# A change to a kernel

A Trainium2 kernel in Tile. Each change is traced through the code before it is run; then its result is given, and at the end why.

## The inputs

From the reference program:

~~~python
D_MODEL = 1024
BATCH = 1
SEQ = 1024
DEPTH = 1
GRID_W = 64
HEAD_DIM = 64
N_Q_HEADS = 8
N_KV_HEADS = 2
GQA_GROUP = N_Q_HEADS // N_KV_HEADS
ATTN_WIDTH = N_Q_HEADS * HEAD_DIM
KV_WIDTH = N_KV_HEADS * HEAD_DIM
Q_BLOCK = 128
AXIAL_DIM = HEAD_DIM // 2
ROPE_THETA = 10000.0
CHUNK = 128
N_GROUPS = 8
GMLP_WIDTH = 512
GROUP_DIM = GMLP_WIDTH // N_GROUPS
N_BRANCHES = 2
EPS = 1e-6
IN_SIZES = (ATTN_WIDTH, KV_WIDTH, KV_WIDTH, ATTN_WIDTH,
            GMLP_WIDTH, GMLP_WIDTH, GMLP_WIDTH, N_BRANCHES * D_MODEL)
IN_WIDTH = sum(IN_SIZES)
IN_SPLITS = tuple(int(s) for s in np.cumsum(IN_SIZES)[:-1])
kernel_name = "hybrid_gqa_axialrope_gmlp_gated_merge"
_drawn_inputs = setup_inputs
def setup_inputs(seed: int = 0) -> dict:
    key = jax.random.key(seed)
    ks = jax.random.split(key, 16)
    L = DEPTH
    nrm = lambda k, shape, fan: jax.random.normal(k, shape, jnp.float32) * (fan ** -0.5)
    return {
        "x": jax.random.normal(ks[0], (BATCH, SEQ, D_MODEL), jnp.float32),
        "norm_gain": 1.0 + 0.05 * jax.random.normal(ks[1], (L, D_MODEL), jnp.float32),
        "w_in": nrm(ks[2], (L, D_MODEL, IN_WIDTH), D_MODEL),
        "q_gain": 1.0 + 0.05 * jax.random.normal(ks[3], (L, HEAD_DIM), jnp.float32),
        "k_gain": 1.0 + 0.05 * jax.random.normal(ks[4], (L, HEAD_DIM), jnp.float32),
        "w_proj_attn": nrm(ks[5], (L, ATTN_WIDTH, D_MODEL), ATTN_WIDTH),
        "ln_v_gain": 1.0 + 0.05 * jax.random.normal(ks[6], (L, GMLP_WIDTH), jnp.float32),
        "ln_v_bias": 0.02 * jax.random.normal(ks[7], (L, GMLP_WIDTH), jnp.float32),
        "w_spatial": nrm(ks[8], (L, N_GROUPS, CHUNK, CHUNK), CHUNK),
        "b_spatial": 1.0 + 0.05 * jax.random.normal(ks[9], (L, N_GROUPS, CHUNK), jnp.float32),
        "w_proj_gmlp": nrm(ks[10], (L, GMLP_WIDTH, D_MODEL), GMLP_WIDTH),
        "b_merge": 0.02 * jax.random.normal(ks[11], (L, N_BRANCHES, D_MODEL), jnp.float32),
        "w_out": nrm(ks[12], (L, D_MODEL, D_MODEL), D_MODEL),
        "final_gain": 1.0 + 0.05 * jax.random.normal(ks[13], (D_MODEL,), jnp.float32),
    }
def setup_inputs(seed=0):
    import zlib
    import numpy as np
    out = dict(_drawn_inputs(seed))
    spreads = {}
    factors = {'q_gain': 8.0,
     'k_gain': 8.0,
     'w_proj_attn': 3.203,
     'ln_v_gain': 5.473,
     'ln_v_bias': 29.435,
     'b_spatial': 5.721,
     'b_merge': 8.0}
    for name, (base, spread) in spreads.items():
        noise = np.random.default_rng([zlib.crc32(name.encode()), seed]).standard_normal(out[name].shape)
        drawn = base * np.exp(spread * noise) if base else spread * noise
        out[name] = __import__('jax').numpy.asarray(drawn.astype(out[name].dtype))
    for name, factor in factors.items():
        out[name] = (out[name] * factor).astype(out[name].dtype)
    return out
~~~

## The kernel

This version passes the check below. Parts that the changes do not touch are left out, as marked.

~~~python
import math
from contextlib import ExitStack
import concourse.bass as bass
import concourse.tile as tile
from concourse import mybir
from concourse.masks import make_identity
from concourse._compat import with_exitstack
F32 = mybir.dt.float32
F32R = mybir.dt.float32r
F16 = mybir.dt.float16
AF = mybir.ActivationFunctionType
ALU = mybir.AluOpType
AX = mybir.AxisListType
P = 128
NT = 8
D = 1024
# ... lines 17 to 20 left out
W_VIN, W_Q, W_KV, W_TR, W_PROJ, W_OUT = 0, 4, 8, 10, 38, 46
C_GAIN, C_BM, C_LNG, C_LNB, C_BSP, C_QG, C_QGS, C_KG, C_KGS, C_COS, C_SIN, C_END = (
    0, 8, 24, 28, 32, 544, 608, 672, 736, 800, 1312, 1824)
@with_exitstack
def hybrid_block_kernel(
# ... lines 26 to 28 left out
    xT: bass.AP,
    wall: bass.AP,
    cst: bass.AP,
    fgr: bass.AP,
    wsp: bass.AP,
    out: bass.AP,
):
    nc = tc.nc
    act, dve, pool, pe = nc.scalar, nc.vector, nc.gpsimd, nc.tensor
    sb = ctx.enter_context(tc.tile_pool(name="sb", bufs=1))
    ps = ctx.enter_context(tc.tile_pool(name="ps", bufs=1, space=bass.MemoryType.PSUM))
# ... lines 40 to 52 stand in the diff
        return sb.tile([P, n], F32, tag=f"sm{n}", bufs=8 if n == 1 else 3, name=name)
    def const(shape, name, dt=F32):
        return sb.tile(shape, dt, tag=name, bufs=1, name=name)
    def ps_s(name):
        return ps.tile([P, 1024], F32, tag="S", bufs=3, name=name)
    def ps_o(name):
        return ps.tile([P, 512], F32, tag="o", bufs=1, name=name)
    def ps_z(name):
        return ps.tile([P, 512], F32, tag="z", bufs=1, name=name)
    def ps_oz(i, name):
        return (ps_z if i % 2 else ps_o)(name)
    def H(h):
        return slice(512 * h, 512 * h + 512)
    def C(c):
        return slice(128 * c, 128 * c + 128)
    def heads(ap):
        return ap.rearrange("p (h d) -> p h d", d=64)
    mhalf = const([P, 16], "mhalf")
# ... lines 71 to 75 left out
    cs = const([P, C_BSP], "cs")
    gain = cs[:, C_GAIN:C_GAIN + 8]
    ident = t2("ident")[:, 0:P]
    make_identity(nc, ident)
    identr = const([P, P], "identr", F32R)
    dve.tensor_copy(identr, ident)
    ones = t2("ones")[:, 0:P]
# ... lines 83 to 90 left out
    def split(hi, lo, raw, eng, eng_lo=dve):
        hi_part(eng, hi, raw)
        eng_lo.tensor_tensor(out=lo, in0=raw, in1=hi if hi.dtype == F16 else hi.bitcast(F32), op=ALU.subtract)
    def load_w(i, half, tag="wraw", bufs=4):
        raw = sb.tile([P, 512], F32, tag=tag, bufs=bufs, name=f"wraw{i}{half}")
        nc.sync.dma_start(out=raw, in_=wall[i, :, H(half)])
        return raw
    def stream_w(i, half, eng=pool, eng_lo=dve):
        raw = load_w(i, half)
        hi = sb.tile([P, 512], F32R, tag="wh", bufs=3, name=f"wh{i}{half}")
        lo = sb.tile([P, 512], F32R, tag="wl", bufs=3, name=f"wl{i}{half}")
        split(hi, lo, raw, eng, eng_lo)
        return hi, lo
    def power_rstd(dst, ssq, n, inv):
        dve.tensor_scalar(out=dst, in0=ssq, scalar1=inv, scalar2=EPS, op0=ALU.mult, op1=ALU.add)
        pool.tensor_tensor(out=dst, in0=dst, in1=mhalf[:, 0:n], op=ALU.pow)
# ... lines 107 to 119 stand in the diff
            if dt == 0 and i == 0:
                nc.scalar.dma_start(out=cs, in_=cst[:, 0:C_BSP])
            if dt == 0 and i != 1:
                first_w(i // 2)
        for r in cuts:
# ... lines 125 to 164 stand in the diff
        for j in range(2):
            dt = 2 * i + j
            if dt == 0:
# ... lines 168 to 174 stand in the diff
            elif j == 0:
                wh, wl = stream_w(W_KV + i // 2, i % 2, act)
# ... lines 177 to 198 stand in the diff
        src = kvb[b].rearrange("p (t e) -> p t e", e=256)
# ... lines 200 to 206 stand in the diff
        pt = ps_oz(len(nscale), f"us{name}")
        for i in range(n):
            pe.matmul(pt[:, 0:1], mscale.broadcast_to([P, P]), ss[:, i:i + 1], start=(i == 0), stop=(i == n - 1))
        sc = sb.tile([P, 2], F32, tag=tag, bufs=bufs, name=f"sc{name}")
        act.copy(sc[:, 1:2], pt[:, 0:1])
        pool.tensor_scalar(out=sc[:, 1:2], in0=sc[:, 1:2], scalar1=1.0, scalar2=1e-30, op0=ALU.mult, op1=ALU.add)
        pool.tensor_tensor(out=sc[:, 0:1], in0=sc[:, 1:2], in1=mhalf[:, 0:1], op=ALU.pow)
        pool.tensor_tensor(out=sc[:, 1:2], in0=sc[:, 1:2], in1=sc[:, 0:1], op=ALU.mult)
        pool.tensor_scalar(out=sc[:, 1:2], in0=sc[:, 1:2], scalar1=gsc[:, 1:2], scalar2=1.0, op0=ALU.mult, op1=ALU.mult)
        return sc
# ... lines 217 to 300 stand in the diff
        act.activation(t, t, AF.Tanh, scale=2.0 * GELU_C * 0.044715)
        dve.scalar_tensor_tensor(out=t, in0=t, scalar=1.0, in1=w, op0=ALU.add, op1=ALU.mult)
    def v_post(c, g):
        st = small(f"st{c}", 6)
        dve.bn_stats(st, g)
        mv = small(f"mv{c}", 2)
        dve.bn_aggr(mv, st)
        rs = small(f"rs{c}")
        power_rstd(rs, mv[:, 1:2], 1, 1.0)
        dve.tensor_scalar(out=g, in0=g, scalar1=mv[:, 0:1], scalar2=rs, op0=ALU.subtract, op1=ALU.mult)
        vh = sb.tile([P, 512], F32R, tag="wh", bufs=3, name=f"vh{c}")
        vl = sb.tile([P, 512], F32R, tag="wl", bufs=3, name=f"vl{c}")
        split(vh, vl, g, act)
        return vh, vl
    def spatial(c, vhl):
        vh, vl = vhl
        pt = ps_s(f"sp{c}")
# ... lines 318 to 321 left out
        for g2 in range(2):
            rows = slice(64 * g2, 64 * g2 + 64)
# ... lines 324 to 352 left out
    def q_post(g, qst):
# ... lines 354 to 357 left out
        for k in range(2):
            tt = 2 * g + k
            qs = t4("og", f"qs{tt}", F32R).rearrange("p (h d) -> p h d", d=128)
            act.copy(qs[:, :, 0:64], q4[:, k])
            dve.tensor_tensor(out=qs[:, :, 64:128], in0=q4[:, k], in1=qs[:, :, 0:64].bitcast(F32), op=ALU.subtract)
            full = ps_s(f"qtp{tt}") if QTP[g] == "s" else None
            for hh in range(2):
                if full is not None:
                    pt = full[:, H(hh)]
                else:
                    pt = {"o": ps_o, "z": ps_z, "S": ps_s}[QTP[g][hh]](f"qtp{tt}{hh}")
                for h in range(4):
                    pe.transpose(pt[:, C(h)].bitcast(F32R), qs[:, 4 * hh + h, :], identr)
                for i in range(2):
# ... lines 372 to 388 stand in the diff
    tabq = [tq[:, H(i)] for i in range(2)]
    nc.sync.dma_start(out=rtk[:, 0, :], in_=cst[:, C_COS:C_END])
    gq = t2("gq")
    nc.sync.dma_start(out=gq[:, 0:256], in_=cst[:, C_QG:C_QG + 256])
    dve.tensor_scalar(out=gq[:, 0:128], in0=gq[:, 0:128], scalar1=0.125, scalar2=None, op0=ALU.mult)
    for tab, o in (((rtk[:, 1, H(0)], rtk[:, 1, H(1)]), 128), (tabq, 0)):
        for half in range(2):
            dve.tensor_tensor(
                out=heads(tab[half]), in0=heads(rtk[:, 0, H(half)]),
                in1=gq[:, None, o + 64 * half:o + 64 * half + 64].broadcast_to([P, 8, 64]),
# ... lines 399 to 412 stand in the diff
    vab, dgv, vinv = (vscr[:, C(i)] for i in range(3))
    e2 = vscr[:, 384:448]
    dve.tensor_reduce(out=vab, in_=vn.rearrange("p (t e) -> p e t", e=128), axis=AX.X, op=ALU.max,
                      apply_absolute_value=True)
    vmx = small("vmx")
    pt = ps_o("vabT")
    pe.transpose(pt[:, 0:P], vab, identr.bitcast(F32))
    dve.tensor_reduce(out=vmx, in_=pt[:, 0:P], axis=AX.X, op=ALU.max)
    dve.tensor_scalar(out=vmx, in0=vmx, scalar1=1e-30, scalar2=None, op0=ALU.max)
    dve.tensor_scalar(out=dgv, in0=identr.bitcast(F32), scalar1=vmx, scalar2=None, op0=ALU.mult)
    pt = ps_z("vmxB")
    pe.matmul(pt[:, 0:P], ones, dgv, start=True, stop=True)
    dve.reciprocal(vinv, pt[:, 0:P])
    dve.tensor_tensor(out=e2, in0=identr[:, 0:64].bitcast(F32), in1=identr[:, 64:128].bitcast(F32), op=ALU.add)
    dve.tensor_tensor(out=vab.rearrange("p (v d) -> p v d", v=2), in0=pt[:, 0:P].rearrange("p (v d) -> p v d", v=2),
                      in1=e2[:, None, :].broadcast_to([P, 2, 64]), op=ALU.mult)
    vsc = const([P, 2], "vsc")
    dve.tensor_reduce(out=vsc, in_=vab.rearrange("p (v d) -> p v d", v=2), axis=AX.X, op=ALU.add)
    dve.tensor_scalar(out=vsc, in0=vsc, scalar1=1.0 / (PSCALE * VSCALE), scalar2=None, op0=ALU.mult)
    dve.tensor_tensor(out=v3, in0=v3, in1=vinv[:, None, :].broadcast_to([P, 8, 128]), op=ALU.mult)
    v4 = vn.rearrange("p (t h d) -> p t h d", h=2, d=64)
    act.activation(vS[:, :, :, 0:64], v4, AF.Copy, scale=VSCALE)
    dve.scalar_tensor_tensor(out=vS[:, :, :, 64:128], in0=v4, scalar=VSCALE, in1=vS[:, :, :, 0:64],
# ... lines 436 to 450 stand in the diff
        pt = ps_oz(t2k, f"ktp{t2k}")
        for s in range(2):
            for k in range(2):
                pe.transpose(pt[:, C(2 * s + k)].bitcast(F32R), khl[s][:, C(2 * t2k + k)], identr)
# ... lines 455 to 461 stand in the diff
                else:
                    act.copy(dst, src)
    qsts = {}
    def q_group(g):
        sp = ps_s(f"q{g}")
# ... lines 467 to 474 stand in the diff
    def all_scales():
        n = len(order)
        ss = const([P, n, 2], "wss")
        for i, o in enumerate(order):
            for h in range(2):
                raw = load_w(W_TR + base[o[0]] + int(o[1]), h)
                act.activation(raw, raw, AF.Square, accum_out=ss[:, i, h:h + 1])
        s1 = const([P, n], "wsum")
        dve.tensor_reduce(out=s1, in_=ss, axis=AX.X, op=ALU.add)
        pt = ps_o("wus")
        pe.matmul(pt[:, 0:n], mscale.broadcast_to([P, P]), s1, start=True, stop=True)
        s0 = const([P, n], "wsc0")
        dve.tensor_scalar(out=s1, in0=pt[:, 0:n], scalar1=1.0, scalar2=1e-30, op0=ALU.mult, op1=ALU.add)
        pool.tensor_tensor(out=s0, in0=s1, in1=mhalf[:, 0:n], op=ALU.pow)
        dve.tensor_tensor(out=s1, in0=s1, in1=s0, op=ALU.mult)
        dve.tensor_scalar(out=s1, in0=s1, scalar1=gsc[:, 1:2], scalar2=None, op0=ALU.mult)
        for i, o in enumerate(order):
            wsc[o] = s0[:, i:i + 1], s1[:, i:i + 1]
# ... lines 493 to 527 stand in the diff
                                 in1=bterm[:, t:t + 1, :].broadcast_to([P, 8, 128]),
                                 op0=ALU.mult, op1=ALU.add)
    def z_mm(o, ws, h):
        for dt in range(8):
            wh, wl = (ws[:, dt // 4, k, C(dt % 4)] for k in range(2))
            pe.matmul(o, wh, x16[dt][:, 0, H(h)], start=(dt == 0), stop=False)
            pe.matmul(o, wh, x16[dt][:, 1, H(h)], start=False, stop=False)
            pe.matmul(o, wl, x16[dt][:, 0, H(h)], start=False, stop=(dt == 7))
    def silu2(zp, sc, name):
        t = t2(f"{name}t")
        act.activation(t, zp, AF.Tanh, scale=sc)
        dve.scalar_tensor_tensor(out=t, in0=t, scalar=1.0, in1=zp, op0=ALU.add, op1=ALU.mult)
# ... lines 540 to 545 left out
    def fill_u(et, h, ws):
        zp = fill_bank(f"u{et}{h}")
        ws, sc = ws
# ... lines 549 to 556 left out
        ws, bsc[et] = ws
# ... lines 558 to 560 left out
    og, gat, bsc = {}, {}, {}
    def fill_a(et, h, ws):
        zp = fill_bank(f"ga{et}{h}")
        ws, sc = ws
# ... lines 565 to 574 left out
    avs = const([P, 4], "avs")
    T16 = {}
    WENG = (act, pool)
    GSP = (act, act)
    GLO = (dve, dve, dve, dve)
    PTAG = ("T16", "P", "P")
    QTAG = ("T16", "p16", "p16")
    LATE = (1, 5)
    PMIN, QMIN = 12, 12
    def scores(j, qt, h):
        sp = ps_s(f"s{j}{qt}{h}")
# ... lines 586 to 593 stand in the diff
        Pt = t4(PTAG[n % len(PTAG)] if n >= PMIN else "P", f"P{j}{qt}{h}")
        rsum = small(f"rsum{j}{qt}{h}")
        act.activation(Pt, sp, AF.Exp, bias=nm, accum_out=rsum)
        ri = small(f"ri{j}{qt}{h}")
        act.mul(ri, rsum, 1.0 / PSCALE)
        dve.reciprocal(ri, ri)
        p16 = t4(QTAG[n % len(QTAG)] if n >= QMIN else "p16", f"p16{j}{qt}{h}", F16, (P, 2048))
        hi, lo = p16[:, 0:1024], p16[:, 1024:2048]
        act.activation(hi, Pt, AF.Copy, scale=ri)
        dve.scalar_tensor_tensor(out=lo, in0=Pt, scalar=ri, in1=hi, op0=ALU.mult, op1=ALU.subtract)
        if h == 0:
            T16[j, qt] = sb.tile([P, 2, 16, 128], F16, tag="ptr", bufs=2, name=f"T{j}{qt}")
        nc.sync.dma_start_transpose(T16[j, qt][:, h], p16)
    def mix(j, qt):
        v = j // 2
        ot = ps_o(f"o{j}{qt}")
        T = T16[j, qt]
# ... lines 611 to 623 left out
    for i, (k, et, h) in enumerate(halves[ramp:]):
# ... lines 625 to 634 left out
    for i, f in enumerate(halves[:ramp]):
        run_fill(*f)
        if f[2]:
            prep_next()
        if i in late:
            q_post(late[i], qsts[late[i]])
    for n in range(32):
        if ramp + n in late:
            q_post(late[ramp + n], qsts[late[ramp + n]])
        for m in (2 * n + ahead, 2 * n + ahead + 1):
            if m < 64:
                scores(*hs[m])
        mix(*hs[2 * n][:2])
        for f in plan.get(n, []):
# ... lines 649 to 661 stand in the diff
    def proj_b(dt):
        yp = ps_s(f"yb{dt}")
# ... lines 664 to 670 stand in the diff
        def put(key, raw):
            i = count[0]
            count[0] += 1
            hi, lo = alloc(key, i)
            split(hi, lo, raw, e_hi[i % len(e_hi)], e_lo[i % len(e_lo)])
            for j in range(n):
                B.setdefault(key, []).append((hi[:, j, :], lo[:, j, :]))
        def sub(i, dst, u, v):
            e_sub[i].tensor_tensor(out=dst, in0=u, in1=v, op=ALU.subtract)
# ... lines 680 to 690 left out
    def seven(name, n, w, B, c, weights):
        def product(key, raw):
            hi, lo = weights(key, raw)
# ... lines 694 to 697 left out
        def add(dst, bank, other):
# ... lines 699 to 705 left out
        add(c[1][0], product("T3", a21), c[0][1])
        o = product("T1", s1)
        add(c[1][1], o, c[1][0])
        add(c[0][1], o, c[0][1])
        add(c[0][1], product("22", s2), c[0][1])
        yield
        add(c[1][0], product("T4", a22), c[1][0])
        yield
    def sums(a11, a12, a21, a22, s1, s2):
        dve.tensor_tensor(out=s1, in0=a21, in1=a22, op=ALU.add)
        dve.tensor_tensor(out=s2, in0=s1, in1=a11, op=ALU.subtract)
# ... lines 717 to 728 stand in the diff
    ALO = (dve, dve)
    XSUB = (dve, dve, dve, dve)
    XHI = (act, act)
    XLO = (dve, dve)
# ... lines 733 to 750 stand in the diff
        for r in range(2):
            dt = j + 4 * r
            for h in range(2):
                t = q[r, h] = xraw[dt][:, None, H(h)]
                dve.scalar_tensor_tensor(out=xraw[dt][:, H(h)], in0=xraw[dt][:, H(h)], scalar=gs[:, dt:dt + 1],
                                         in1=rB[:, H(h)], op0=ALU.mult, op1=ALU.mult)
        if j == 0:
            room = [x16[k][:, :, H(1)] for k in range(4)]
        elif j == 1:
            room = [t4("og", f"xf{j}{k}", F16, (P, 2048)).rearrange("p (n f t) -> p n f t", n=2, f=2) for k in range(2)]
            room = [t[:, n] for t in room for n in range(2)]
        else:
            t = sb.tile([P, 4, 2, 512], F16, tag="ptr", bufs=2, name=f"xf{j}")
# ... lines 764 to 780 left out
        for key, dt, h in (("11", j, 0), ("22", j + 4, 1), ("21", j + 4, 0)):
# ... lines 782 to 799 left out
            t = sb.tile([P, 2, 256], F32R, tag="wh", bufs=WHB, name=f"wp{b}{i}{key}")
# ... lines 801 to 805 left out
    def pair_weights(dt):
        t = t8("qT", 4, f"graw{dt}", F32)
        nc.sync.dma_start(out=t[:, 0, :], in_=wall[W_TR + 20 + dt])
        nc.sync.dma_start(out=t[:, 1, :], in_=wall[W_TR + 12 + dt])
        a21, a22, a11, a12 = (t[:, k, H(h)] for k in range(2) for h in range(2))
        ss = small(f"gss{dt}", 4)
        for i, t in enumerate((a21, a22, a11, a12)):
            act.activation(junk(f"gsq{dt}{i}"), t, AF.Square, accum_out=ss[:, i:i + 1])
        sc = unit_scale(ss, 4, f"g{dt}")
        return sums(a11, a12, a21, a22, t2(f"s1{dt}"), t2(f"s2{dt}")), sc
    def pair(dt, w, sc):
        def weights(key, raw):
# ... lines 818 to 854 stand in the diff
            hi, lo = t[:, 0, :], t[:, 1, :]
        elif dt < 6:
            t = t8("ptr", 2, f"yhl{dt}")
            hi, lo = t[:, 0, :], t[:, 1, :]
        else:
            hi, lo = (t4("T16", f"y{k}{dt}", F32R) for k in "hl")
        act.activation(hi, ys[dt], AF.Copy, scale=0.5)
        dve.scalar_tensor_tensor(out=lo, in0=ys[dt], scalar=0.5, in1=hi.bitcast(F32), op0=ALU.mult, op1=ALU.subtract)
        yhl[dt] = hi, lo
# ... lines 864 to 866 left out
    for step in MORDER.split():
# ... lines 868 to 877 left out
        elif step[0] == "g":
            gates[i] = pair(i, *pws.pop(i))
            try_merge(i)
        elif step[0] == "a":
            t = t8("qT", 4, f"ya{i}", F32)
            for k in range(2):
                yas[2 * i + k] = t[:, k, :]
            proj_pair(i, 0, GA, [yas[2 * i], yas[2 * i + 1]])
            for k in range(2):
                try_merge(2 * i + k)
# ... lines 888 to 894 stand in the diff
        dve.scalar_tensor_tensor(out=xn, in0=xn, scalar=rs, in1=fg, op0=ALU.mult, op1=ALU.mult)
        nc.sync.dma_start(out=out[C(tt), :], in_=xn)
    def finish_last(tt, h, o, ss):
        xn, y = xr[tt], sqy[:, 1, :]
        dve.tensor_tensor(out=xn[:, H(h)], in0=o, in1=xn[:, H(h)], op=ALU.add)
        act.activation(sqy[:, 0, H(h)], xn[:, H(h)], AF.Square, accum_out=ss[:, h:h + 1])
        if h == 0:
            dve.tensor_scalar(out=ss[:, 2:3], in0=ss[:, 0:1], scalar1=1.0 / D, scalar2=EPS, op0=ALU.mult, op1=ALU.add)
        else:
            dve.scalar_tensor_tensor(out=ss[:, 2:3], in0=ss[:, 1:2], scalar=1.0 / D, in1=ss[:, 2:3],
                                     op0=ALU.mult, op1=ALU.add)
# ... lines 906 to 908 left out
        pool.tensor_tensor(out=ss[:, 3:4], in0=ss[:, 2:3], in1=mhalf[:, 0:1], op=ALU.pow)
        act.activation(y[:, H(0)], y[:, H(0)], AF.Copy, scale=ss[:, 3:4])
        nc.scalar.dma_start(out=out[C(tt), H(0)], in_=y[:, H(0)])
        dve.tensor_scalar(out=y[:, H(1)], in0=y[:, H(1)], scalar1=ss[:, 3:4], scalar2=None, op0=ALU.mult)
        nc.sync.dma_start(out=out[C(tt), H(1)], in_=y[:, H(1)])
    for dt in range(EARLY, 8):
        out_weight(dt)
        split_y(dt)
    xr = [t4(tag, f"xr{i}") for i, tag in enumerate("P P p16 p16 rB".split())]
    xr4 = sb.tile([P, 4, 1024], F32, tag="vm", bufs=1, name="xr4")
# ... lines 919 to 925 stand in the diff
    def out_mm(sp, tt, dt, h):
        (yh, yl), (ph, pl) = yhl[dt], who[dt]
        mm3(sp, yh[:, C(tt)], yl[:, C(tt)], ph[:, H(h)], pl[:, H(h)], dt == 0, dt == 7)
    FIRST = 3
    sps = [ps_s(f"out{tt}") for tt in range(FIRST)]
    for dt in range(8):
        for tt in range(FIRST):
            for h in range(2):
                out_mm(sps[tt][:, H(h)], tt, dt, h)
    for tt in range(FIRST, 7):
        sps.append(ps_s(f"out{tt}"))
# ... lines 937 to 943 left out
    for tt in range(7):
# ... lines 945 to 948 left out
def _layout(a):
# ... lines 950 to 960 left out
    wall = np.concatenate([nat(slice(1792, 2304), 2), nat(slice(0, 512), 2), nat(slice(512, 768), 4),
# ... lines 962 to 975 left out
    cst = np.concatenate([
# ... lines 977 to 979 left out
    wsp = a["w_spatial"][0].transpose(2, 0, 1).reshape(128, 1024)
# ... lines 981 to 983 left out
def kernel(**inputs):
# ... lines 985 to 992 left out
    for name, a in zip(_NAMES, _layout(ins)):
        arrays[f"in_{name}_dram"] = a
        args.append(nc.dram_tensor(f"in_{name}_dram", a.shape, _mybir.dt.from_np(a.dtype), kind="ExternalInput").ap())
    args.append(nc.dram_tensor("out_0_dram", (1024, 1024), _mybir.dt.float32, kind="ExternalOutput").ap())
# ... lines 997 to 1000 left out
~~~

## The check

Each version is built for the chip and then run in the instruction-level simulator with its race detector on. The run must end, and the outputs must be finite and agree with the reference within bounds. A version can fail by a data race, a semaphore race, a deadlock, NaN or inf, wrong values, a read of memory that it has not written, or a refusal by the build. The simulator fills memory that was never written with NaN and refuses most reads of bytes that still belong to an earlier tile. Tile gives a tile its slot at its first write; tiles of one tag take their slots in the order in which the code first writes them, while other ready work may be reordered; a deadlock over slots is found when the kernel is built.

## Change 1, to the kernel above

~~~diff
--- before.py
+++ after.py
@@ -40,13 +40,17 @@
     NWARM = 10
     NWE = (act, act)
     NWL = (dve, dve)
-    BUFS = {"xr": 10, "F": 3, "G": 3, "T16": 4, "vS": 1, "P": 2, "p16": 2, "og": 2, "rB": 1, "gg": 6}
+    BUFS = {"xa": 4, "T16": 4, "vS": 1, "P": 2, "p16": 2, "og": 2, "rB": 1, "gg": 6}
     def t4(tag, name, dt=F32, shape=(P, 1024)):
         return sb.tile(list(shape), dt, tag=tag, bufs=BUFS[tag], name=name)
     def t2(name, dt=F32):
         return sb.tile([P, 512], dt, tag="t2", bufs=4, name=name)
     def t8(tag, bufs, name, dt=F32R):
         return sb.tile([P, 2, 1024], dt, tag=tag, bufs=bufs, name=name)
+    def tX(name, dt=F32R):
+        return t8("X", 8, name, dt)
+    def tX16(name):
+        return sb.tile([P, 2, 2, 1024], F16, tag="X", bufs=8, name=name)
     def junk(name):
         return ps_o(name)
     def small(name, n=1):
@@ -107,13 +111,13 @@
     warmp = ps_z("warmp")
     for i in range(NWARM):
         pe.matmul(warmp[:, 0:P], ones, ones, start=True, stop=True)
-    xraw0 = []
+    xh, xl = [], []
     def first_w(j):
         nc.sync.dma_start(out=wr[:, 256 * j:256 * j + 256], in_=wall[W_KV, :, 256 * j:256 * j + 256])
     def load_x(dt):
-        raw = t4("xr", f"xraw{dt}")
-        hi = t4("F", f"xh{dt}", F32R)
-        lo = t4("G", f"xl{dt}", F32R)
+        raw = t4("T16", f"xraw{dt}")
+        t = tX(f"xhl{dt}")
+        hi, lo = t[:, 0, :], t[:, 1, :]
         cuts = [slice(0, 256), slice(256, 512), H(1)] if dt == 0 else [H(0), H(1)] if dt < 3 else [slice(0, 1024)]
         for i, r in enumerate(cuts):
             nc.sync.dma_start(out=raw[:, r], in_=xT[C(dt), r])
@@ -125,40 +129,17 @@
             act.activation(hi[:, r], raw[:, r], AF.Copy, scale=gain[:, dt:dt + 1])
             dve.scalar_tensor_tensor(out=lo[:, r], in0=raw[:, r], scalar=gain[:, dt:dt + 1], in1=hi[:, r].bitcast(F32),
                                      op0=ALU.mult, op1=ALU.subtract)
-        xraw0.append(raw)
-        return hi, lo
-    ssq = []
-    def add_square(dt):
-        t = t4("T16", f"xsq{dt}")
-        act.activation(t, xraw0[dt], AF.Square)
-        if dt in SQNEW:
-            ssq.append(t)
-        else:
-            dve.tensor_tensor(out=ssq[-1], in0=ssq[-1], in1=t, op=ALU.add)
-        if dt + 1 in SQNEW or dt == 7:
-            for tt in range(NT):
-                with tc.high_priority():
-                    pe.matmul(sst[:, tt:tt + 1], ssq[-1][:, C(tt)], ones[:, 0:1], start=(len(ssq) == 1 and tt == 0),
-                              stop=(dt == 7 and tt == NT - 1))
-    SQNEW = (0, 3, 6)
+        xh.append(hi)
+        xl.append(lo)
+    ssx = const([P, NT], "ssx")
+    def add_square(tt):
+        xn = t4("og", f"xn{tt}")
+        nc.sync.dma_start(out=xn, in_=x[C(tt), :])
+        act.activation(xn, xn, AF.Square, accum_out=ssx[:, tt:tt + 1])
     def mm3(o, ah, al, bh, bl, start, stop):
         pe.matmul(o, ah, bh, start=start, stop=False)
         pe.matmul(o, ah, bl, start=False, stop=False)
         pe.matmul(o, al, bh, start=False, stop=stop)
-    sst = ps_o("sst")
-    def gain_scale():
-        gsq = small("gsq")
-        act.activation(gs, gain, AF.Square, accum_out=gsq)
-        ssp = ps_z("ssx")
-        pe.matmul(ssp[:, 16:17], ones, gsq, start=True, stop=True)
-        dve.tensor_scalar(out=gsc[:, 0:1], in0=ssp[:, 16:17], scalar1=2.0 ** -16, scalar2=1e-30, op0=ALU.mult, op1=ALU.add)
-        pool.tensor_tensor(out=gsc[:, 0:1], in0=gsc[:, 0:1], in1=mhalf[:, 0:1], op=ALU.pow)
-        dve.reciprocal(gsc[:, 1:2], gsc[:, 0:1])
-        dve.tensor_scalar(out=gs, in0=gain, scalar1=gsc[:, 0:1], scalar2=None, op0=ALU.mult)
-        dve.tensor_scalar(out=bmh, in0=cs[:, C_BM:C_BM + 16], scalar1=0.5, scalar2=None, op0=ALU.mult)
-    gs = const([P, NT], "gs")
-    gsc = const([P, 2], "gsc")
-    bmh = const([P, 16], "bmh")
     kvs = [ps_s(f"kv{b}") for b in range(2)]
     kvb = [s[:, H(h)] for s in kvs for h in range(2)]
     for i in range(4):
@@ -168,7 +149,7 @@
                 wh = sb.tile([P, 512], F32R, tag="wh", bufs=3, name="whk0")
                 wl = sb.tile([P, 512], F32R, tag="wl", bufs=3, name="wlk0")
                 wr = sb.tile([P, 512], F32, tag="wraw", bufs=4, name="wrawk0")
-            xhi, xlo = load_x(dt)
+            load_x(dt)
             if i == 0:
                 r = slice(256 * j, 256 * j + 256)
                 split(wh[:, r], wl[:, r], wr[:, r], act)
@@ -177,22 +158,8 @@
             r = slice(256 * j, 256 * j + 256)
             for tt in range(NT):
                 o = kvb[tt // 2][:, 256 * (tt % 2):256 * (tt % 2) + 256]
-                mm3(o, xhi[:, C(tt)], xlo[:, C(tt)], wh[:, r], wl[:, r],
+                mm3(o, xh[dt][:, C(tt)], xl[dt][:, C(tt)], wh[:, r], wl[:, r],
                     dt == 0 and tt % 2 == 0, dt == 7 and tt % 2 == 1)
-            add_square(dt)
-            if dt == 3:
-                gain_scale()
-    rstd = const([P, NT], "rstd")
-    rstdh = const([P, NT], "rstdh")
-    rsq = const([P, NT], "rsq")
-    rB = t4("rB", "rB")
-    with tc.high_priority():
-        power_rstd(rstd, sst[:, 0:NT], NT, 1.0 / D)
-        dve.tensor_scalar(out=rstdh, in0=rstd, scalar1=0.5, scalar2=None, op0=ALU.mult)
-        rp = ps_s("rb")
-        for tt in range(NT):
-            pe.matmul(rp[:, C(tt)], rstdh[:, tt:tt + 1].broadcast_to([P, P]), identr.bitcast(F32), start=True, stop=True)
-        act.copy(rB, rp)
     kn = t4("T16", "kn")
     vn = t4("T16", "vn")
     for b in range(4):
@@ -200,7 +167,54 @@
         r = slice(256 * b, 256 * b + 256)
         act.copy(kn[:, r].rearrange("p (t e) -> p t e", e=128), src[:, :, 0:128])
         dve.tensor_copy(vn[:, r].rearrange("p (t e) -> p t e", e=128), src[:, :, 128:256])
+    def nat_weights(first, dts, between=None):
+        ws = []
+        for dt in dts:
+            raw = load_w(first + dt // 2, dt % 2)
+            if dt % 2 == 0:
+                hi = t4("P" if dt < 4 else "p16", f"nh{first}{dt}", F32R)
+            if dt % 4 == 0:
+                lo = t8("ptr", 2, f"nl{first}{dt}")
+            l = lo[:, dt % 4 // 2, H(dt % 2)]
+            split(hi[:, H(dt % 2)], l, raw, NWE[dt % 2], NWL[dt % 2])
+            ws.append((hi[:, H(dt % 2)], l))
+            if between is not None:
+                between(dt)
+        return ws
+    def nat_group(name, g, ws):
+        sp = ps_s(f"{name}{g}")
+        for dt in range(8):
+            for k in range(2):
+                c = C(2 * g + k)
+                mm3(sp[:, H(k)], xh[dt][:, c], xl[dt][:, c], ws[dt][0], ws[dt][1], dt == 0, dt == 7)
+        return sp
+    wv = nat_weights(W_VIN, range(8), add_square)
+    ssp = ps_z("ssx")
+    gsq = small("gsq")
+    gs = const([P, NT], "gs")
+    act.activation(gs, gain, AF.Square, accum_out=gsq)
+    pe.matmul(ssp[:, 16:17], ones, gsq, start=True, stop=True)
+    gsc = const([P, 2], "gsc")
+    dve.tensor_scalar(out=gsc[:, 0:1], in0=ssp[:, 16:17], scalar1=2.0 ** -16, scalar2=1e-30, op0=ALU.mult, op1=ALU.add)
+    pool.tensor_tensor(out=gsc[:, 0:1], in0=gsc[:, 0:1], in1=mhalf[:, 0:1], op=ALU.pow)
+    dve.reciprocal(gsc[:, 1:2], gsc[:, 0:1])
+    dve.tensor_scalar(out=gs, in0=gain, scalar1=gsc[:, 0:1], scalar2=None, op0=ALU.mult)
+    rstd = const([P, NT], "rstd")
+    power_rstd(rstd, ssx, NT, 1.0 / D)
+    bmh = const([P, 16], "bmh")
+    dve.tensor_scalar(out=bmh, in0=cs[:, C_BM:C_BM + 16], scalar1=0.5, scalar2=None, op0=ALU.mult)
+    rstdh = const([P, NT], "rstdh")
+    dve.tensor_scalar(out=rstdh, in0=rstd, scalar1=0.5, scalar2=None, op0=ALU.mult)
+    rsq = const([P, NT], "rsq")
     dve.tensor_tensor(out=rsq, in0=rstd, in1=rstd, op=ALU.mult)
+    rB = t4("rB", "rB")
+    with tc.high_priority():
+        rp = [ps_z("rb0"), ps_o("rb1")]
+        for tt in range(NT):
+            pe.matmul(rp[tt // 4][:, C(tt % 4)], rstdh[:, tt:tt + 1].broadcast_to([P, P]), identr.bitcast(F32),
+                      start=True, stop=True)
+        for h in range(2):
+            act.copy(rB[:, H(h)], rp[h])
     nscale = []
     def unit_scale(ss, n, name, tag="sc", bufs=3):
         nscale.append(name)
@@ -217,84 +231,35 @@
     def split16(hi, lo, raw, sc, how):
         act.activation(hi, raw, AF.Copy, scale=sc)
         dve.scalar_tensor_tensor(out=lo, in0=raw, scalar=sc, in1=hi, op0=ALU.mult, op1=ALU.subtract)
-    def nat_load(first, raws, name):
+    def nat_scale(first, name):
         ss = small(f"ss{name}", 8)
         for dt in range(8):
-            nc.sync.dma_start(out=raws[dt], in_=wall[first + dt // 2, :, H(dt % 2)])
-        return ss
-    def nat_scale(raws, ss, dst, name):
-        for dt in range(8):
-            act.activation(dst[dt][:, 0, :], raws[dt], AF.Square, accum_out=ss[:, dt:dt + 1])
+            raw = load_w(first + dt // 2, dt % 2)
+            act.activation(raw, raw, AF.Square, accum_out=ss[:, dt:dt + 1])
         dve.tensor_reduce(out=ss[:, 0:1], in_=ss, axis=AX.X, op=ALU.add)
+        nscale.clear()
         return unit_scale(ss, 1, name)
-    def nat_split(dt, raws, dst, sc):
-        split16(dst[dt][:, 0, :], dst[dt][:, 1, :], raws[dt], sc[:, 0:1], "dve")
-        return dst[dt][:, 0, :], dst[dt][:, 1, :]
-    x16 = []
-    def norm_all():
-        def raw_part(dt):
-            dve.scalar_tensor_tensor(out=xraw0[dt], in0=xraw0[dt], scalar=gs[:, dt:dt + 1], in1=rB, op0=ALU.mult, op1=ALU.mult)
-        raw_part(0)
-        for dt in range(8):
-            if dt < 7:
-                raw_part(dt + 1)
-            t = sb.tile([P, 2, 1024], F16, tag="xr", bufs=BUFS["xr"], name=f"x16{dt}")
-            act.copy(t[:, 0, :], xraw0[dt])
-            dve.tensor_tensor(out=t[:, 1, :], in0=xraw0[dt], in1=t[:, 0, :], op=ALU.subtract)
-            x16.append(t)
+    x16, xpair = {}, {}
+    def load_pair(k):
+        xpair[k] = t8("qT", 4, f"xp{k}", F32)
+        for i in range(2):
+            nc.sync.dma_start(out=xpair[k][:, i, :], in_=xT[C(2 * k + i), :])
+    def norm_part(dt):
+        raw = xpair[dt // 2][:, dt % 2, :]
+        dve.scalar_tensor_tensor(out=raw, in0=raw, scalar=gs[:, dt:dt + 1], in1=rB, op0=ALU.mult, op1=ALU.mult)
+    def norm_split(dt):
+        raw = xpair[dt // 2][:, dt % 2, :]
+        if dt < 4:
+            t = sb.tile([P, 2, 1024], F16, tag="xa", bufs=BUFS["xa"], name=f"x16{dt}")
+        else:
+            if dt % 2 == 0:
+                x16["t"] = tX16(f"x16{dt}")
+            t = x16["t"][:, dt % 2]
+        act.copy(t[:, 0, :], raw)
+        dve.tensor_tensor(out=t[:, 1, :], in0=raw, in1=t[:, 0, :], op=ALU.subtract)
+        x16[dt] = t
     def nat_part(o, dt, tt, w):
         mm3(o, x16[dt][:, 0, C(tt)], x16[dt][:, 1, C(tt)], w[0], w[1], dt == 0, dt == 7)
-    def quads(tags, name, dt):
-        r = []
-        for i, tag in enumerate(tags):
-            if tag == "ptr":
-                t = sb.tile([P, 8, 512], dt, tag="ptr", bufs=2, name=f"{name}{i}") if dt == F16 else \
-                    sb.tile([P, 4, 512], dt, tag="ptr", bufs=2, name=f"{name}{i}")
-            elif tag == "kT":
-                t = sb.tile([P, 8, 512], dt, tag="kT", bufs=1, name=f"{name}{i}")
-            else:
-                t = t4(tag, f"{name}{i}", dt, (P, 2048)).rearrange("p (n t) -> p n t", t=512)
-            if dt == F16:
-                r += [t[:, 2 * k:2 * k + 2, :] for k in range(t.shape[1] // 2)]
-            else:
-                r += [t[:, k, :] for k in range(t.shape[1])]
-        return r
-    rv = quads(("ptr", "ptr"), "rawv", F32)
-    wv16 = quads(("P", "P", "p16", "p16"), "wv16", F16)
-    ssv = nat_load(W_VIN, rv, "v")
-    scv = nat_scale(rv, ssv, wv16, "v")
-    scv2 = small("scv2")
-    dve.tensor_scalar(out=scv2, in0=scv[:, 1:2], scalar1=2.0, scalar2=None, op0=ALU.mult)
-    vsp = [ps_s(f"v{g}") for g in range(3)]
-    with tc.high_priority(), tc.manual_schedule(engines={dve.engine, act.engine}):
-        norm_all()
-    wv = [nat_split(dt, rv, wv16, scv) for dt in range(8)]
-    for dt in range(6):
-        for c in range(6):
-            nat_part(vsp[c // 2][:, H(c % 2)], dt, c, wv[dt])
-    for c in range(6):
-        for dt in (6, 7):
-            nat_part(vsp[c // 2][:, H(c % 2)], dt, c, wv[dt])
-    wsh = t4("og", "wsh", F32R)
-    wsl = t4("og", "wsl", F32R)
-    wsr = []
-    for h in range(2):
-        raw = sb.tile([P, 512], F32, tag="wraw", bufs=4, name=f"wspr{h}")
-        wsr.append(raw)
-        nc.sync.dma_start(out=raw, in_=wsp[:, H(h)])
-        split(wsh[:, H(h)], wsl[:, H(h)], raw, act)
-    bsp = t2("bsp")
-    nc.sync.dma_start(out=bsp, in_=cst[:, C_BSP:C_BSP + 512])
-    bterm = sb.tile([P, 4, 128], F32, tag="wraw", bufs=4, name="bterm")
-    for h in range(2):
-        pt = ps_o(f"wsum{h}")
-        pe.matmul(pt, ones, wsr[h], start=True, stop=True)
-        for t in (2 * h, 2 * h + 1):
-            for g2 in range(2):
-                rows = slice(64 * g2, 64 * g2 + 64)
-                dve.scalar_tensor_tensor(
-                    out=bterm[rows, t, :], in0=pt[rows, C(2 * (t % 2) + g2)], scalar=cs[rows, C_LNB + t:C_LNB + t + 1],
-                    in1=bsp[rows, C(t)], op0=ALU.mult, op1=ALU.add)
     def gelu_of_half(w, t):
         act.activation(t, w, AF.Square, scale=2.0)
         dve.scalar_tensor_tensor(out=t, in0=t, scalar=1.0 / 0.044715, in1=w, op0=ALU.add, op1=ALU.mult)
@@ -372,17 +337,71 @@
                     act.copy(qT[2 * hh + i][:, :, C(tt)],
                              pt[:, 256 * i:256 * i + 256].rearrange("p (h t) -> p h t", t=128))
     QTP = ("oz", "oo", "s", "s")
-    QTMP = ("P", "p16", "T16", "T16")
+    QTMP = ("p16", "p16", "T16", "T16")
+    QST = ("P", "P", "T16", "T16")
     vm = sb.tile([P, 4, 1024], F32, tag="vm", bufs=1, name="vm")
     vst = {}
-    def v_gelu(c, src):
-        if c % 4 == 0:
-            vst["t"] = t8("qT", 4, f"vst{c}", F32)
-        vst[c] = vst["t"][:, c % 4 // 2, H(c % 2)]
-        act.activation(vst[c], src, AF.Gelu_apprx_tanh, scale=scv2)
+    def v_group(g):
+        sp = nat_group("v", g, wv)
+        for k in range(2):
+            c = 2 * g + k
+            if c % 4 == 0:
+                vst["t"] = t8("qT", 4, f"vst{c}", F32)
+            vst[c] = vst["t"][:, c % 4 // 2, H(c % 2)]
+            act.activation(vst[c], sp[:, H(k)], AF.Gelu_apprx_tanh, scale=rstd[:, c:c + 1])
     def v_finish(g):
         for c in (2 * g, 2 * g + 1):
             spatial(c, v_post(c, vst[c]))
+    wsh = t4("og", "wsh", F32R)
+    wsl = t4("og", "wsl", F32R)
+    wsr = []
+    for h in range(2):
+        raw = sb.tile([P, 512], F32, tag="wraw", bufs=4, name=f"wspr{h}")
+        wsr.append(raw)
+        nc.sync.dma_start(out=raw, in_=wsp[:, H(h)])
+        split(wsh[:, H(h)], wsl[:, H(h)], raw, act)
+    bsp = t2("bsp")
+    nc.sync.dma_start(out=bsp, in_=cst[:, C_BSP:C_BSP + 512])
+    bterm = sb.tile([P, 4, 128], F32, tag="wraw", bufs=4, name="bterm")
+    for h in range(2):
+        pt = ps_o(f"wsum{h}")
+        pe.matmul(pt, ones, wsr[h], start=True, stop=True)
+        for t in (2 * h, 2 * h + 1):
+            for g2 in range(2):
+                rows = slice(64 * g2, 64 * g2 + 64)
+                dve.scalar_tensor_tensor(
+                    out=bterm[rows, t, :], in0=pt[rows, C(2 * (t % 2) + g2)], scalar=cs[rows, C_LNB + t:C_LNB + t + 1],
+                    in1=bsp[rows, C(t)], op0=ALU.mult, op1=ALU.add)
+    v_group(0)
+    for k in range(3):
+        load_pair(k)
+    v_group(1)
+    for dt in range(4):
+        norm_part(dt)
+        norm_split(dt)
+    load_pair(3)
+    v_group(2)
+    norm_part(4)
+    norm_part(5)
+    with tc.high_priority():
+        scq = nat_scale(W_Q, "q")
+    qc = const([P, 2], "qc")
+    dve.tensor_scalar(out=qc[:, 1:2], in0=scq[:, 1:2], scalar1=2.0, scalar2=None, op0=ALU.mult)
+    dve.tensor_scalar(out=qc[:, 0:1], in0=qc[:, 1:2], scalar1=qc[:, 1:2], scalar2=1.0 / 64, op0=ALU.mult, op1=ALU.mult)
+    v_finish(0)
+    v_group(3)
+    norm_part(6)
+    norm_part(7)
+    for dt in range(4, 8):
+        norm_split(dt)
+    wq = []
+    for dt in range(8):
+        if dt % 4 == 0:
+            wqt = sb.tile([P, 4, 2, 512], F16, tag="ptr", bufs=2, name=f"wq{dt}")
+        raw = load_w(W_Q + dt // 2, dt % 2)
+        wq.append((wqt[:, dt % 4, 0, :], wqt[:, dt % 4, 1, :]))
+        split16(*wq[dt], raw, scq[:, 0:1], "dve")
+    v_finish(1)
     ktmp = t4("T16", "ktmp")
     rtk = t8("qT", 4, "rtk", F32)
     tq = t4("T16", "tabq")
@@ -399,14 +418,8 @@
                 op=ALU.mult)
     Aq, Bq = (heads(t) for t in tabq)
     Ak, Bk = (heads(rtk[:, 1, H(i)]) for i in range(2))
-    rq = quads(("kT",), "rawq", F32)
-    wq16 = quads(("ptr", "ptr"), "wq16", F16)
-    ssqw = nat_load(W_Q, rq, "q")
-    scq = nat_scale(rq, ssqw, wq16, "q")
-    qc = const([P, 2], "qc")
-    dve.tensor_scalar(out=qc[:, 1:2], in0=scq[:, 1:2], scalar1=2.0, scalar2=None, op0=ALU.mult)
-    dve.tensor_scalar(out=qc[:, 0:1], in0=qc[:, 1:2], scalar1=qc[:, 1:2], scalar2=1.0 / 64, op0=ALU.mult, op1=ALU.mult)
     vS = sb.tile([P, 8, 2, 128], F16, tag="vS", bufs=1, name="vS")
+    kT = [tX(f"kT{v}") for v in range(2)]
     v3 = vn.rearrange("p (t e) -> p t e", e=128)
     dve.tensor_tensor(out=v3, in0=v3, in1=rstd[:, :, None].broadcast_to([P, 8, 128]), op=ALU.mult)
     vscr = t2("vscr")
@@ -436,15 +449,6 @@
                              op0=ALU.mult, op1=ALU.subtract)
     head_norm(kn, ktmp, 0, 8, "kf")
     rope(kn, ktmp, Ak, Bk, 8, 2)
-    for c in range(6):
-        v_gelu(c, vsp[c // 2][:, H(c % 2)])
-    sp = ps_s("v3")
-    for c in (6, 7):
-        for dt in range(8):
-            nat_part(sp[:, H(c % 2)], dt, c, wv[dt])
-        v_gelu(c, sp[:, H(c % 2)])
-    wq = [nat_split(dt, rq, wq16, scq) for dt in range(8)]
-    kT = sb.tile([P, 4, 1024], F32R, tag="kT", bufs=1, name="kT")
     khl = [t4("T16", f"k{i}", F32R) for i in ("hi", "lo")]
     split(khl[0], khl[1], kn, act)
     for t2k in range(4):
@@ -455,7 +459,7 @@
         p3 = pt.rearrange("p (s k) -> p s k", s=2)
         for v in range(2):
             for half in range(2):
-                dst = kT[64 * half:64 * half + 64, 2 * v:2 * v + 2, 256 * t2k:256 * t2k + 256]
+                dst = kT[v][64 * half:64 * half + 64, :, 256 * t2k:256 * t2k + 256]
                 src = p3[64 * v:64 * v + 64]
                 if half == v:
                     dve.tensor_copy(dst, src)
@@ -467,8 +471,10 @@
         for dt in range(8):
             for k in range(2):
                 nat_part(sp[:, H(k)], dt, 2 * g + k, wq[dt])
-        qsts[g] = t4("T16", f"qst{g}")
+        qsts[g] = t4(QST[g], f"qst{g}")
         act.copy(qsts[g], sp)
+    q_group(0)
+    q_group(1)
     order = ["u2", "a0", "u0", "b1", "u1", "u3", "a1", "b0", "b2", "b3", "a2", "a3"]
     ws = {}
     base = {"a": 0, "u": 4, "b": 8}
@@ -493,35 +499,33 @@
     wsc = {}
     def prep(k, et):
         name = f"{k}{et}"
-        t = sb.tile([P, 2, 2, 512], F16, tag=WT[0], bufs=BUFS[WT.pop(0)], name=f"w{name}")
+        if not wt:
+            w = sb.tile([P, 2, 2, 2, 512], F16, tag="X", bufs=8, name=f"w{name}")
+            wt.extend(w[:, k] for k in range(2))
+        t = wt.pop(0)
         sc = wsc[name]
         for i in range(2):
             raw = load_w(W_TR + base[k] + et, i)
             split16(t[:, i, 0, :], t[:, i, 1, :], raw, sc[0], "dve")
         ws[k, et] = t, sc[1]
-    WT = "F G F G F G xr xr F G F G".split()
+    wt = []
     todo = list(order)
     def prep_next(n=1):
         for _ in range(n):
             if todo:
                 o = todo.pop(0)
                 prep(o[0], int(o[1]))
-    v_finish(0)
     all_scales()
-    v_finish(1)
-    q_group(0)
     v_finish(2)
-    prep_next()
-    q_group(1)
-    v_finish(3)
-    prep_next()
     qT = [t8("qT", 4, f"qT{j}") for j in range(4)]
     q_post(0, qsts[0])
+    q_group(2)
     prep_next()
-    q_group(2)
+    v_finish(3)
     q_post(1, qsts[1])
     prep_next()
     q_group(3)
+    prep_next(2)
     for t in range(4):
         m3 = vm[:, t, :].rearrange("p (c i) -> p c i", i=128)
         dve.scalar_tensor_tensor(out=m3, in0=m3, scalar=cs[:, C_LNG + t:C_LNG + t + 1],
@@ -586,8 +590,8 @@
         v = j // 2
         qs = qT[j][:, h, C(qt)]
         for hf in range(2):
-            pe.matmul(sp[:, H(hf)], qs, kT[:, 2 * v, H(hf)], start=True, stop=False)
-            pe.matmul(sp[:, H(hf)], qs, kT[:, 2 * v + 1, H(hf)], start=False, stop=True)
+            pe.matmul(sp[:, H(hf)], qs, kT[v][:, 0, H(hf)], start=True, stop=False)
+            pe.matmul(sp[:, H(hf)], qs, kT[v][:, 1, H(hf)], start=False, stop=True)
         nm = small(f"nm{j}{qt}{h}")
         dve.tensor_reduce(out=nm, in_=sp, axis=AX.X, op=ALU.max, negate=True)
         n = 16 * j + 2 * qt + h
@@ -649,13 +653,14 @@
             run_fill(*f)
             if f[2]:
                 prep_next()
-    gmh = sb.tile([P, 4, 1024], F32R, tag="kT", bufs=1, name="gmh")
-    gml = []
+    gmh, gml = [], []
     for et in range(4):
-        gml.append(t4(("xr", "xr", "F", "G")[et], f"gml{et}", F32R))
+        t = tX(f"gm{et}")
+        gmh.append(t[:, 0, :])
+        gml.append(t[:, 1, :])
         sc = bsc[et]
-        act.activation(gmh[:, et, :], vm[:, et, :], AF.Copy, scale=sc)
-        dve.scalar_tensor_tensor(out=gml[et], in0=vm[:, et, :], scalar=sc, in1=gmh[:, et, :].bitcast(F32),
+        act.activation(gmh[et], vm[:, et, :], AF.Copy, scale=sc)
+        dve.scalar_tensor_tensor(out=gml[et], in0=vm[:, et, :], scalar=sc, in1=gmh[et].bitcast(F32),
                                  op0=ALU.mult, op1=ALU.subtract)
     y_hi = sb.tile([P, 4, 1024], F32, tag="vm", bufs=1, name="y47")
     ys = [t4(("P", "p16")[dt // 2], f"y{dt}") if dt < 4 else y_hi[:, dt - 4, :] for dt in range(8)]
@@ -664,7 +669,7 @@
         hi, lo = stream_w(W_PROJ + dt, 1, act, dve)
         for h in range(2):
             for et in range(4):
-                mm3(yp[:, H(h)], hi[:, C(et)], lo[:, C(et)], gmh[:, et, H(h)], gml[et][:, H(h)], et == 0, et == 3)
+                mm3(yp[:, H(h)], hi[:, C(et)], lo[:, C(et)], gmh[et][:, H(h)], gml[et][:, H(h)], et == 0, et == 3)
         act.copy(ys[dt], yp)
     def make_forms(q, n, alloc, B, e_sub, e_hi, e_lo):
         count = [0]
@@ -717,12 +722,11 @@
         dve.tensor_tensor(out=a21, in0=a11, in1=a21, op=ALU.subtract)
         return a11, a12, a21, a22, s1, s2
     GPW = "dve"
-    GGTAGS = "G G G rB"
-    GAT = ("F F", "F xr", "T16 T16", "T16 T16", "kT", "kT", "xr vS")
+    GAT = ("X", "X", "T16 T16", "T16 T16", "X", "X", "rB vS")
     W16B = 4
     WHB = 3
     YB = 2
-    XT = ("G", "T16", "T16", "T16")
+    XT = ("X", "T16", "T16", "T16")
     WPL = (dve, dve)
     ASUB = (dve, dve, dve, dve)
     AHI = (act, act)
@@ -733,18 +737,16 @@
     XCS = (0, 1, 3, 5)
     EARLY = 2
     MORDER = "w0 g0 w1 g1 w2 A a0 g2 w3 g3 w4 a1 g4 w5 g5 w6 a2 g6 w7 a3 o g7"
-    gk = []
     def g_tile(key, i):
-        if GAT[i] == "kT":
-            if not gk:
-                t = sb.tile([P, 4, 2, 512], F32R, tag="kT", bufs=1, name="gk")
-                gk.extend(t[:, k] for k in range(4))
-            return gk.pop(0), gk.pop(0)
+        if GAT[i] == "X":
+            t = tX(f"gf{key}").rearrange("p k (j t) -> p k j t", j=2)
+            return t[:, 0], t[:, 1]
         return [t4(GAT[i].split()[p], f"gf{key}{p}", F32R).rearrange("p (j t) -> p j t", j=2) for p in range(2)]
     XB, xraw = {}, {}
     def load_chunk(j):
+        t = tX(f"xraw{j}", F32) if XT[j] == "X" else None
         for dt in (j, j + 4):
-            xraw[dt] = t4(XT[j], f"xraw{dt}")
+            xraw[dt] = t4(XT[j], f"xraw{dt}") if t is None else t[:, dt // 4, :]
             nc.sync.dma_start(out=xraw[dt], in_=xT[C(dt), :])
     def x_chunk(j):
         q = {}
@@ -818,37 +820,38 @@
             t = sb.tile([P, 2, 512], F16, tag="wl", bufs=3, name=f"wg{dt}{key}")
             split16(t[:, 0], t[:, 1], raw, sc[:, 0:1], GPW)
             return t[:, 0], t[:, 1]
-        ga, gb = (t4(GGT.pop(0), f"g{k}{dt}") for k in "ab")
+        t = tX(f"gg{dt}", F32)
+        ga, gb = t[:, 0, :], t[:, 1, :]
         it = seven(f"g{dt}", 4, w, XB, [halves_of(ga), halves_of(gb)], weights)
         next(it)
         act.activation(ga, ga, AF.Tanh, bias=bmh[:, dt:dt + 1], scale=sc[:, 1:2])
         next(it)
         act.activation(gb, gb, AF.Tanh, bias=bmh[:, 8 + dt:9 + dt], scale=sc[:, 1:2])
         return ga, gb
-    GGT = GGTAGS.split() * 16
     def merge(dt, ga, gb, ya):
         dve.scalar_tensor_tensor(out=ga, in0=ga, scalar=1.0, in1=ya, op0=ALU.add, op1=ALU.mult)
         dve.scalar_tensor_tensor(out=ys[dt], in0=gb, scalar=1.0, in1=ys[dt], op0=ALU.add, op1=ALU.mult)
         dve.tensor_tensor(out=ys[dt], in0=ys[dt], in1=ga, op=ALU.add)
     gates, GA, pws, yas = {}, {}, {}, {}
     yhl, who = {}, []
-    wor, who4 = [], []
+    wor = []
     def load_out():
         for dt in range(8):
-            raw = t4("F F F xr T16 T16 T16 T16".split()[dt], f"wor{dt}")
+            if dt < 4 and dt % 2 == 0:
+                t = tX(f"wor{dt}", F32)
+            raw = t[:, dt % 2, :] if dt < 4 else t4("T16", f"wor{dt}")
             nc.sync.dma_start(out=raw, in_=wall[W_OUT + dt])
             wor.append(raw)
     def out_weight(dt):
-        if dt == 0:
-            who4.append(sb.tile([P, 4, 1024], F32R, tag="kT", bufs=1, name="who"))
-        if dt < 2:
-            hi, lo = who4[0][:, 2 * dt, :], who4[0][:, 2 * dt + 1, :]
+        if WOT[dt] == "X":
+            t = tX(f"wo{dt}")
+            hi, lo = t[:, 0, :], t[:, 1, :]
         else:
-            hi, lo = (t4(t, f"wo{dt}{k}", F32R) for k, t in enumerate(WOT[dt - 2].split()))
+            hi, lo = (t4(t, f"wo{dt}{k}", F32R) for k, t in enumerate(WOT[dt].split()))
         act.copy(hi, wor[dt])
         dve.tensor_tensor(out=lo, in0=wor[dt], in1=hi.bitcast(F32), op=ALU.subtract)
         who.append((hi, lo))
-    WOT = ("xr vS", "xr xr", "xr xr", "og og", "xr xr", "xr xr")
+    WOT = ("X", "X", "X", "xa xa", "xa xa", "og og", "X", "X")
     def split_y(dt):
         if dt < 4:
             t = t8("qT", 4, f"yhl{dt}")
@@ -888,7 +891,7 @@
     def finish(tt):
         xn = xr[tt]
         rs = small(f"rs{tt}")
-        sq = t4("G", f"sq{tt}")
+        sq = sqs[tt % 2]
         act.activation(sq, xn, AF.Square, accum_out=rs)
         dve.tensor_scalar(out=rs, in0=rs, scalar1=1.0 / D, scalar2=EPS, op0=ALU.mult, op1=ALU.add)
         pool.tensor_tensor(out=rs, in0=rs, in1=mhalf[:, 0:1], op=ALU.pow)
@@ -919,7 +922,8 @@
     xr += [xr4[:, i, :] for i in range(3)]
     for i in range(8):
         nc.sync.dma_start(out=xr[i], in_=x[C(i), :])
-    fg = t4("G", "fg")
+    fg = tX("fg", F32)[:, 0, :]
+    sqs = [tX(f"sq{i}", F32)[:, 0, :] for i in range(2)]
     nc.sync.dma_start(out=fg, in_=fgr)
     sqy = t8("qT", 4, "sqy", F32)
     sums = small("sums", 4)
~~~

### Trace

1. Hunks in order.
   - Tags `xr`, `F`, `G` become `xa` (4) and `X` (8 slots); helpers `tX`, `tX16`.
   - `load_x` takes raw from `T16` and hi/lo from one `X` tile. Squares come from natural `x` in `og`, summed into `ssx`.
   - The kv loop uses `xh`/`xl`, and `sst` goes.
   - V is computed with raw F32R weights (`P`, `p16`, `ptr`) and scaled by `rstd`. `rB` is made in banks z and o.
   - `x16` is rebuilt from a reloaded `xT` in `qT` slots: 0..3 in `xa`, 4..7 in two `X` tiles.
   - `QTMP` and `QST` change; v and q groups are reordered; `kT` becomes two `X` tiles.
   - `prep` puts two weights in each `X` tile, and `v_finish(3)` moves behind `q_post(0)`.
   - Tail: `gm`, `gf`, `gg`, `xraw0`, `wor`, `wo`, `fg`, `sq` go to `X`; `rB` enters `GAT`.

2. Space. The old tags took xr 10×4 + F 3×4 + G 3×4 + kT 16 = 80 KiB per partition. The new take xa 4×4 + X 8×8 = 80 KiB. Every `X` shape is 8192 bytes: `[2,1024]` F32, `[2,2,1024]` F16, `[2,2,2,512]` F16. `ssx` adds 32 bytes before padding. No growth of note.

3. Statistics. `act.activation(xn, xn, AF.Square, accum_out=ssx[:, tt:tt + 1])` sums one token's 1024 features per partition, for tt 0..7 through the `between` call. `power_rstd(rstd, ssx, NT, 1.0 / D)` follows all eight columns. Column tt holds token 128·tt+p, the layout `sst` had. `mhalf[:, 0:8]` covers it. GpSimd's pow touches SBUF only, which matters because the Trainium skill's PSUM page says that engine cannot access PSUM.

4. Is V's scale still right? The old path used x·gain·rstd/2 with scaled weights and `scv2` doubled. `nat_group` now multiplies gain·x by the unscaled W. The output partition is the token, so `scale=rstd[:, c:c + 1]` is the right per-partition factor, and nothing needs doubling. Weight indices `first + dt // 2`, `H(dt % 2)` equal the old loader's.

5. PSUM. Each half-bank group in `nat_group` starts at dt 0 in its own 512-column bank (`H(k)`). `rb0` and `rb1` each receive four disjoint 128-column products with start and stop. Per the Trainium skill on PSUM, a start clears bits over the bank, not data, so the earlier columns stay. z order is warmp, ssx, rb0, then `usq`: after `nscale.clear()` and one append the length is 1, so z. S runs kv0, kv1, v0, v1, v2, sp0, sp1, v3, and each is evacuated by work that does not need a later S tile.

6. `X` in the first half. xhl0..7 fill all eight slots. The ninth, `x164`, is first written in `norm_split(4)`, after `v_group(3)`, the last reader of `xh`/`xl`. Then come `x166`, `kT0`, `kT1`: four held. Four remain, eight prepared weights. Four preps precede the fills, and one follows each finished pair of halves. Prep 8 (fifth tile) comes after weight 4 is used, so the tile of weights 0 and 1 is free; prep 10 needs weights 2 and 3, also used. No cycle. The generator's `k` has its own scope, so the key `ws[k, et]` is unharmed.

7. `qT`. First writes: vst0, xp0, xp1, xp2, all four slots. `load_pair(3)` needs xp0, released by `norm_split(0)` and `(1)`, which precede it and need only `rB`, `gs` and `xa`. vst4 takes xp1's slot after `norm_split(3)`. xp2 and xp3 go after `norm_split(7)`; rtk then fits.

8. Suspicion: does `q_post(0)` before `v_finish(3)` deadlock? `qs = t4("og", ...)` needs an `og` slot, but `wsh` and `wsl` hold both until spatial 7. The fourth `qT` tile also needs vst4, read by `v_finish(3)`. So `q_post(0)` waits on code behind it.
   - What `v_finish(3)` needs: `wh`, `wl`, small tiles, S, `vm`. The printed lines take nothing from `og`, `qT`, o or z, the tags blocked by `qs0` and its transposes.
   - S ahead of it: q2, whose copy goes to `T16`. There `vn`, `ktmp` and `kn` are free by then, with `khi`/`klo` due after their transposes; only `tabq` stays. `q_post(0)`'s temporary is p16, not T16.
   - `prep_next` in between needs `X` (free, step 6) and `wraw`, where only `bterm` stays.
   Tag order is kept and `v_finish(3)` has no dependence on the blocked copies, so it may be placed first. The wait is one-way, though the scratch of `head_norm` and the spatial tail are left out.

9. P, p16, ptr. nh tiles take P, P, p16, p16, and nl both `ptr`, until `v_group(3)`. `wq` follows it in `ptr`; qst0 and qst1 take P; temporaries take p16. Scores claim P later, after `q_post(1)`. For T16, qst2, qst3, tabq and one temporary make four; the next temporary follows the first's release. No knot.

10. `x16` bytes. `norm_part` reads xp after its DMA, and both halves of each x16 tile are written before `q_group(0)`. The x4..7 views `x16["t"][:, dt % 2]` have shape [P,2,1024], matching `nat_part` and `z_mm`. `room = x16[k][:, :, H(1)]` for k 0..3 lands in `xa`, held until the gate products end; `wo3` and `wo4` ask for `xa` after the `MORDER` loop.

11. Tail of `X`. gm 4 + xraw0 1 + x164 and x166, which the gate products still read, = 7. Then gg0, gg1, four `gf`, x164 and x166 make 8; merges at a0..a3 return gg tiles; with two `wor` tiles, in code order written only after a3's reads of the `gf` tiles, at most 8. At the end wo0, 1, 2, 6, 7 are five, plus fg, sq0, sq1: exactly eight once both `wor` tiles go, after `out_weight(3)`. wo7 is written before fg. It fits.

12. `rB` in `GAT[6]`: its last reads are in `x_chunk`, whose forms g0 consumes before step A; the final `xr` tile asks after a3. `g_tile`'s rearrange gives hi and lo of [P,2,512], as before. `load_chunk(0)` maps dt 0 and 4 to halves 0 and 1. `gmh[et]` and `kT[v][:, 0/1]` match their writers in shape and index. No printed reader of a removed name remains.

13. Weighing. Arithmetic, shapes, space and slot counts close. The riskiest new access is `qs0` in `og` behind `wsh`/`wsl`; it is closed by `v_finish(3)` taking only S, `wh`, `wl` and small tiles, so it can run ahead. The residue is a slot deadlock through left-out lines. The forecast is a pass.

Verdict before the run: it passes the check (chance of passing: 71 in 100).

### Result

The version passed the check.

## Why change 1 passed

A near version deadlocked:

~~~text
DeadlockException: Deadlock detected!
Tile fg_7228 (needed by I-7231, InstDMACopy from kernel.py::927) is waiting for a slot of tag 'rB' of pool 'sb' (bufs=1); all of that tag's slots are held by xr4_7218.
If the tiles on a line above must be live at the same time, raise bufs= for their tag or give some of them another tag.
  line 1001, in kernel: with _tile.TileContext(nc, schedule_with_timeline_sim=True) as tc:
~~~

From that version to this one:

~~~diff
--- before.py
+++ after.py
@@ -923,6 +923,6 @@
     for i in range(8):
         nc.sync.dma_start(out=xr[i], in_=x[C(i), :])
-    fg = t4("rB", "fg")
-    sqs = [t4("T16", f"sq{i}") for i in range(2)]
+    fg = tX("fg", F32)[:, 0, :]
+    sqs = [tX(f"sq{i}", F32)[:, 0, :] for i in range(2)]
     nc.sync.dma_start(out=fg, in_=fgr)
     sqy = t8("qT", 4, "sqy", F32)
~~~

The near version broke at the output tail, in where `fg` lives. The check gives the rule that a tile gets its slot at first write, in code order within a tag; the tile keeps that slot until its last access is done.

In the near version `fg` shared tag `rB`, with `bufs=1`, with the fifth tile of `"P P p16 p16 rB".split()`, named `xr4`. The load loop over `xr[i]` writes that tile before `fg`. `finish(4)` is what uses it up, through `dve.scalar_tensor_tensor(out=xn, in0=xn, scalar=rs, in1=fg, ...)`. That line needs `fg`, the store that reads `xr4` last comes after it, and `fg` needs `xr4`'s slot: a cycle. The message names exactly this, `fg` waiting and `xr4_7218` holding. (The second tile called `xr4` sits in tag `vm` and is not the holder.)

The passing line `fg = tX("fg", F32)[:, 0, :]` leaves the cycle. By then tag `X` holds `wo0`, `wo1`, `wo2`, `wo6`, `wo7`, because the two `wor` tiles end with `out_weight(3)`. With `fg` and two `sqs` that is 8 of 8, and none of the five waits on `fg`. The same diff moved `sqs` out of `T16`; no run with that move alone is shown.

On a chip. No chip run of this version is shown, and a pass in the simulator leaves that open.

The trace in hindsight. The forecast was right. Step 11 decided it: five `wo` tiles plus `fg`, `sq0`, `sq1` recount to exactly eight, in a tag where no holder needs `fg`.

Step 5's "half-bank" is a slip: `H(k)` is 512 fp32 columns, a whole bank. Step 11's "at most 8" is unproved: it leaves out `wo0` and `wo1`, which `range(EARLY, 8)` with `EARLY = 2` implies were made earlier, at a place not printed. Step 6's fill order, step 8's spatial tail, and step 12's "whose forms g0 consumes before step A" also rest on left-out lines.

The result settles step 8's `og` doubt and these slot doubts for the build. Step 13 put the greatest risk on `qs0`; the near run shows that the choice of a tag for `fg` at the tail could also break the build.

To carry over. When a change moves a shared constant tile to a one-slot tag, check whether the tile holding that slot is released only after an instruction that reads the constant. Then count the new tag's live tiles at that first write.
